# Two-layer block mixing mLSTM, local attention, GLA, cross-attention and feed-forward layers

A Trainium2 kernel in raw Bass, and a series of changes to it. Each change is traced through the code, then its result is given.

Each of the `DEPTH` = 2 layers normalises its activations, projects them with weights streamed through a three-slot ring, mixes tokens by mLSTM, neighbourhood attention and gated linear attention, and then applies cross-attention and a gated feed-forward layer. The sync engine loads weight units, the scalar engine splits off `whi`, the vector engine computes `wlo`, and the tensor engine multiplies into eight PSUM banks. `EVENTS` lists in one order every bank fill and every weight unit's last use, and the tensor engine raises `te_done` once per entry, so `DONE` and `USED` turn a name into a count to wait for. The engine that empties a bank raises `drained["A"]` or `drained["D"]`, and `DRAIN` gives each job's place in that engine's order. Before it fills a bank the tensor engine calls `free`, which uses `before` to find the bank's previous job and waits until that job is drained; `turn` makes the same waits itself for its four banks.

## The inputs

The reference program's inputs, by name, type and shape:

~~~text
x: float32 [1, 256, 1024]
mem: float32 [1, 256, 1024]
mix_norm_g: float32 [2, 1024]
w_in: float32 [2, 1024, 3512]
ml_conv_w: float32 [2, 3, 768]
ml_conv_b: float32 [2, 768]
ml_gate_b: float32 [2, 4, 6]
ml_norm_g: float32 [2, 384]
na_rpb: float32 [2, 5, 15, 31]
gla_a_w2: float32 [2, 2, 16, 160]
gla_a_b: float32 [2, 2, 160]
gla_norm_g: float32 [2, 320]
w_out: float32 [2, 1024, 1024]
xattn_norm_g: float32 [2, 1024]
mem_norm_g: float32 [2, 1024]
w_xq: float32 [2, 1024, 1024]
w_xk: float32 [2, 1024, 1024]
w_xv: float32 [2, 1024, 1024]
w_xo: float32 [2, 1024, 1024]
ffn_norm_g: float32 [2, 1024]
w_up: float32 [2, 1024, 5632]
ffn_conv_w: float32 [2, 3, 2816]
ffn_conv_b: float32 [2, 2816]
w_down: float32 [2, 2816, 1024]
final_norm_g: float32 [1024]
~~~

## The kernel

This version passes the check below. Parts that the changes do not touch are left out, as marked.

~~~python
from contextlib import ExitStack
import concourse.bass as bass
from concourse import mybir
F32 = mybir.dt.float32
F32R = mybir.dt.float32r
ALU = mybir.AluOpType
ACT = mybir.ActivationFunctionType
AX = mybir.AxisListType
P = 128
DM, T, DEPTH = 1024, 256, 2
GW, DH = 64, 64
MLH, NAH, GLH = 6, 5, 5
ML, NA, GK, GV = MLH * DH, NAH * DH, GLH * 32, GLH * DH
TT, KT = T // P, DM // P
RANK, LG = 16, 64
NCH = T // LG
XH, XD = 4, 256
FF = 2816
NP = FF // 256
EPS = 1e-6
NEG = -1e30
C_V, C_O, C_G = 2 * ML, 3 * ML, 4 * ML
C_NQ = C_G + 4 * MLH
C_NK, C_NV = C_NQ + NA, C_NQ + 2 * NA
C_GQ = C_NQ + 3 * NA
C_GK = C_GQ + GK
C_GV = C_GK + GK
C_GG = C_GV + GV
C_GA = C_GG + GV
COLS = C_GA + 2 * RANK
def stream():
    def fm(m, *columns):
        return (m, 0, KT, columns)
    def tm(m, c, n):
        return [(m, k, 4, ((c, n),)) for k in (0, 4)]
    u = [fm("w_in", (C_G, 32), (C_GQ + P, 32), (C_GK + P, 32), (C_GA, 32)), fm("w_in", (C_NQ + 256, DH), (C_NK + 256, DH))]
    u += [fm("w_in", (256 * i, 256)) for i in range(3)]
    u += tm("w_in", C_V, ML)
# ... lines 39 to 50 left out
    u.append(("w_down", 2 * NP - 2, 2, ((0, DM),)))
    return u
UNITS = stream()
U = len(UNITS)
WCOLS = [sum(n for _, n in cols) for _, _, _, cols in UNITS]
SIZE = [nk * w for (_, _, nk, _), w in zip(UNITS, WCOLS)]
RING = 3
UW = 2048
assert U % RING == 0
U_V, U_XV, U_WO, U_XQ, U_XO, U_FF = 5, 23, 27, 31, 35, 39
ML_FILL = ((7, ("nq",), (7,)), (8, ("nk",), (6,)), (9, ("gq",), (7,)), (10, ("gk",), (6,)),
           (11, ("nv0", "nv1"), (7, 6)), (13, ("gv0", "gv1"), (7, 6)))
NA_FILL = ((15, ("o0", "o1"), (7, 6)), (17, ("gg0", "gg1"), (7, 6)), (19, ("xk0",), (3,)), (20, ("xk1",), (7,)),
           (21, ("xk2",), (6,)), (22, ("xk3",), (7,)), None)
WIDTH = {"nv0": NA, "gv0": GV, "o0": ML, "gg0": GV}
def unit_a(p):
    return U_FF if p == 0 else U_FF + 2 + 3 * (p - 1)
def unit_d(p):
    return U - 1 if p == NP - 1 else U_FF + 4 + 3 * p
LANDS, SLOT_DMAS = [], [0] * RING
for _u in range(U):
    SLOT_DMAS[_u % RING] += len(UNITS[_u][3])
    LANDS.append(SLOT_DMAS[_u % RING])
def events():
    j = []
    def job(name, bank, by, unit=None):
        j.append((name, bank, by, unit))
    def tm(unit, names, banks, by):
        j.append((None, None, None, unit))
        job(names[0], banks[0], by)
        job(names[1], banks[1], by, unit + 1)
    def fill(f):
        if f and len(f[1]) == 2:
            tm(f[0], f[1], f[2], "A")
        elif f:
            job(f[1][0], f[2][0], "A", f[0])
    job("par", 7, "D")
    for i in range(4):
        job(f"n1_{i}", i, "D")
    job("mix", 4, "A", 0)
    job("nqk4", 5, "A", 1)
    job("gp", 6, "D")
    job("z0", 0, "A")
    job("z1", 1, "A")
    job("qk0", 7, "D", 2)
    job("qk1", 2, "D", 3)
    job("qk2", 3, "D", 4)
    tm(U_V, ("v0", "v1"), (4, 5), "A")
    job("gt", 6, "D")
    for h in range(MLH + 1):
        if h < MLH:
            job(f"mlb{h}", 2 + h % 2, "D")
        if h:
            job(f"mlo{h - 1}", 4 + (h - 1) % 2, "A")
        if h < MLH and h % 2 == 0:
            job(f"mls{h}", 0, "D")
            job(f"mls{h + 1}", 1, "D")
        if h < MLH:
            fill(ML_FILL[h])
    for h in range(NAH + 2):
        if 1 <= h <= NAH:
            job(f"nat{h - 1}", 2 + (h - 1) % 2, "A")
        if h >= 2:
            job(f"nao{h - 2}", 4 + (h - 2) % 2, "D")
        if h == 2:
            for i in range(4):
                job(f"mt_{i}", (5, 7, 2, 1)[i], "D")
        if h < NAH:
            job(f"nas{h}", h % 2, "A")
        fill(NA_FILL[h])
    job("kt0", 5, "D")
    job("kt1", 6, "D")
    for n, b in (("ga", 0), ("kv", 4)):
        for i in range(4):
            job(f"{n}{i}", b + i, "D")
    tm(U_XV, ("xv0_0", "xv0_1"), (0, 1), "A")
    for i in range(4):
        job(f"go{i}", 2 + i, "A")
    tm(U_XV + 2, ("xv1_0", "xv1_1"), (6, 7), "A")
    for i in range(4):
        job(f"mx_{i}", i, "D")
    for n in range(2):
        tm(U_WO + 2 * n, (f"wo{n}_0", f"wo{n}_1"), (4 + 2 * n, 5 + 2 * n), "D")
    for i in range(4):
        job(f"n2_{i}", i, "D")
    for i in range(4):
        job(f"xq{i}", 4 + i, "A", U_XQ + i)
    for n, b, by in (("xs", 0, "A"), ("xt", 4, "A"), ("xo_", 0, "D")):
        for i in range(XH):
            job(f"{n}{i}", b + i, by)
    for n in range(2):
        tm(U_XO + 2 * n, (f"xw{n}_0", f"xw{n}_1"), (4 + 2 * n, 5 + 2 * n), "D")
    for i in range(4):
        job(f"n3_{i}", i, "D")
    for p in range(NP + 1):
        if p < NP:
            job(f"fa{p}", 4 + 2 * (p % 2), "D", unit_a(p))
            job(f"fg{p}", 5 + 2 * (p % 2), "D", unit_a(p) + 1)
        if 0 < p < NP:
            j.append((None, None, None, unit_d(p - 1)))
    for i in range(4):
        job(f"fd{i}", i, "D", U - 1 if i == 3 else None)
    return j
EVENTS = events()
NE = len(EVENTS)
JOBS = [(n, b, d) for n, b, d, _ in EVENTS if n]
NJ = len(JOBS)
DONE = {n: i + 1 for i, (n, _, _, _) in enumerate(EVENTS) if n}
USED = {u: i + 1 for i, (_, _, _, u) in enumerate(EVENTS) if u is not None}
assert len(USED) == U
DRAINS = {e: [n for n, _, d in JOBS if d == e] for e in "AD"}
for _h in range(1, MLH, 2):
    DRAINS["D"].remove(f"mls{_h}")
    DRAINS["D"].insert(DRAINS["D"].index(f"mlb{_h}") + 1, f"mls{_h}")
DRAIN = {n: (e, i + 1) for e in "AD" for i, n in enumerate(DRAINS[e])}
BANK = {n: b for n, b, _ in JOBS}
def before(name):
    i = [n for n, _, _ in JOBS].index(name)
    for k in range(1, NJ + 1):
        n, b, _ = JOBS[(i - k) % NJ]
        if b == BANK[name]:
            return n, k > i
R_MIX, R_XN, R_MN, R_FN, R_MG = 0, 8, 16, 24, 32
R_CW, R_CB, R_GB = 40, 58, 64
RA = 68
RB_W, RB_B, RB = 0, 66, 88
ARENA = 7960
CHAIN = 512
def build(nc, a, out):
    with ExitStack() as ctx:
        def sb(name, shape, dt=F32):
            return ctx.enter_context(nc.sbuf_tensor(name, shape, dt))
        def sem(name):
            return ctx.enter_context(nc.semaphore(name))
        raw = sb("raw", [P, RING, UW])
        whi = sb("whi", [P, RING, UW], F32R)
        wlo = sb("wlo", [P, RING, UW], F32R)
        h = sb("h", [P, TT, DM])
# ... lines 189 to 202 left out
        mlm = sb("mlm", [P, 2, T])
        glm = sb("glm", [P, 2, TT, LG])
        bdm = sb("bdm", [P, 4, DH])
        reset = sb("reset", [P, 2 * T])
        win = sb("win", [P, GW])
# ... lines 208 to 215 left out
        with ExitStack() as early:
            qk = early.enter_context(nc.sbuf_tensor("qk", [P, 6, T], F32))
            naq = early.enter_context(nc.sbuf_tensor("naq", [P, 3, T], F32))
# ... lines 219 to 221 left out
        nak = sb("nak", [P, 3, T])
        mv = sb("mv", [P, TT, MLH, DH + 1])
        eo = sb("eo", [P, TT, ML])
        nav = sb("nav", [P, TT, NA])
        gv = sb("gv", [P, TT, GV])
        gg = sb("gg", [P, TT, GV])
        eg = sb("eg", [P, TT, GV])
# ... lines 229 to 236 left out
        gt = sb("gt", [P, TT, 2, 64])
        em = sb("em", [P, TT, 2, MLH])
        den = sb("den", [P, TT * 2 * MLH])
        hs = sb("hs", [P, 32])
        arena = sb("arena", [P, ARENA])
        used = [0]
        def carve(*shape, at=None, dt=None):
            n = 1
            for s in shape:
# ... lines 246 to 257 left out
        E = carve(2, 768, at=0)
        PT = carve(2, 768)
# ... lines 260 to 283 left out
        ps = [ctx.enter_context(nc.psum_tensor(f"bank{i}", [P, 512], F32)) for i in range(8)]
        def bank(name, *shape):
            v = ps[BANK[name]][:, :]
            if not shape:
                return v
            names = "abcd"[:len(shape)]
            return v.rearrange(f"p ({' '.join(names)}) -> p {' '.join(names)}", **dict(zip(names[1:], shape[1:])))
# ... lines 291 to 347 left out
        NPRM = len(prow) + 1 + 4
        def layer_base(pre, per, l, n):
            return l * per + (pre + n)
        def is_filled(eng, l, name):
            eng.wait_ge(te_done, layer_base(NE, NE, l, DONE[name]))
        def is_used(eng, l, u, back=False):
            eng.wait_ge(te_done, layer_base(0 if back else NE, NE, l, USED[u]))
        def slot_left(eng, l, u):
            is_used(eng, l, (u - RING) % U, u < RING)
        def is_drained(eng, l, name, back=False):
            e, i = DRAIN[name]
            n = len(DRAINS[e])
            eng.wait_ge(drained[e], layer_base(0 if back else n, n, l, i))
        def alone(eng):
            eng.sem_inc(waited, 1)
        block = ctx.enter_context(nc.Block())
        @block.sync
        def _(sp):
            for t in range(TT):
                sp.dma_start(h[:, t, :], a["x"][t * P:(t + 1) * P, :]).then_inc(tok_in, 16)
            with sp.Fori(0, DEPTH) as l:
# ... lines 369 to 372 left out
                def load(u):
                    sp.wait_ge(lo_done, layer_base(0, U, l, u + 1))
                    alone(sp)
                    m, k0, nk, cols = UNITS[u]
                    dst = raw[:, u % RING, 0:SIZE[u]].rearrange("p (k n) -> p k n", k=nk)
                    src = a[m][:, bass.ds(0, a[m].shape[1]), :].rearrange("l r c -> (l r) c")[bass.ds(row[m] + k0 * P, nk * P), :]
                    o = 0
                    for c, n in cols:
                        sp.dma_start(dst[:, :, o:o + n], src[:, c:c + n].rearrange("(k p) n -> p k n", p=P)).then_inc(landed[u % RING], 16)
                        o += n
                load(0)
                load(1)
                sp.wait_ge(const_ready, 1)
                sp.wait_ge(te_done, layer_base(0, NE, l, DONE["par"]))
                alone(sp)
                for tile, r, n, c, src in prow:
# ... lines 389 to 395 left out
                sp.wait_ge(te_done, layer_base(0, NE, l, DONE["z1"]))
                sp.wait_ge(drained["A"], layer_base(0, len(DRAINS["A"]), l, DRAIN["mix"][1]))
                alone(sp)
                sp.dma_start(gbias[:, :], a["ml_gate_b"][bass.ds(lay, 1)].rearrange("o g k -> (o g k)").rearrange("(g k) -> g k", k=1)
# ... lines 400 to 425 left out
            def step(ins):
                n[0] += 1
                ins.then_inc(pool_chain, 1)
                pool.wait_ge(pool_chain, n[0])
            def sel(v, op, fill, base, pat, cm):
                step(g.affine_select(out=v, in_=v, compare_op=op, fill=fill, base=base, pattern=pat, channel_multiplier=cm))
# ... lines 432 to 455 left out
        def _(pe):
# ... lines 457 to 461 left out
            with pe.Fori(0, DEPTH) as l:
                def free(name):
                    prev, back = before(name)
                    is_drained(pe, l, prev, back)
                def have(u):
                    pe.wait_ge(lo_done, layer_base(RING, U, l, u + 1))
                def split_mm(o, s_hi, s_lo, m_hi, m_lo, first, last):
                    mm(o, s_hi, m_hi, start=first, stop=False, skip_group_check=True)
                    mm(o, s_hi, m_lo, start=False, stop=False, skip_group_check=True)
                    return mm(o, s_lo, m_hi, start=False, stop=last, skip_group_check=True)
# ... lines 472 to 484 left out
                def tm_units(u, names, n, group=None):
                    for half in range(2):
                        have(u + half)
                        for t in range(TT):
                            if half == 0:
                                free(names[t])
                            hi = whi[:, (u + half) % RING, 0:4 * n].rearrange("p (k n) -> p k n", k=4)
                            lo = wlo[:, (u + half) % RING, 0:4 * n].rearrange("p (k n) -> p k n", k=4)
                            for k in range(4):
                                kk = 4 * half + k
                                if group and t == 0 and kk % 2 == 0:
                                    xt_ready(f"{group}_{kk // 2}")
                                s = slice(t * P, t * P + P)
                                last = split_mm(bank(names[t])[:, 0:n], xhi[:, kk, s], xlo[:, kk, s],
                                                hi[:, k, :], lo[:, k, :], kk == 0, kk == KT - 1)
                            if half or t:
                                last.then_inc(te_done, 1)
                def fill(f):
                    if f and len(f[1]) == 2:
                        tm_units(f[0], f[1], WIDTH[f[1][0]])
                    elif f:
                        fm_unit(f[0], f[1][0], "mt" if f[1][0] == "xk0" else None)
                def turn(group, src, first, between=None):
                    last_drain = {}
                    for i in range(4):
                        prev, back = before(f"{group}_{i}")
                        e, n = DRAIN[prev]
                        last_drain[e] = max(last_drain.get(e, (0, "", False)), (n, prev, back))
                    assert len({b for _, _, b in last_drain.values()}) == 1
                    for n, prev, back in last_drain.values():
                        is_drained(pe, l, prev, back)
                    for t in range(TT):
                        pe.wait_ge(xn_ready, layer_base(9, 9, l, first + t))
                        for k in range(KT):
                            last = mm(bank(f"{group}_{k // 2}", 2, T)[:, k % 2, t * P:(t + 1) * P],
                                      src[:, t, k * P:(k + 1) * P], dg[:, t, :], start=True, stop=True)
                            if t == TT - 1 and k % 2:
                                last.then_inc(te_done, 1)
                        if between and t == 0:
                            between()
                def xt_ready(name):
                    is_drained(pe, l, name)
                def parameters():
                    pe.wait_ge(prm_in, layer_base(0, 16 * NPRM, l, 16 * NPRM))
                    free("par")
                    nc.tensor.transpose(bank("par")[:, 0:RA], rowa[:, :], ident[0:RA, 0:RA])
                    nc.tensor.transpose(bank("par")[:, P:P + RB], rowb[:, :], ident[0:RB, 0:RB]).then_inc(te_done, 1)
                turn("n1", h, 1, parameters)
                fm_unit(0, "mix", "n1")
                fm_unit(1, "nqk4")
                pe.wait_ge(const_ready, 2)
                free("gp")
                is_drained(pe, l, "mix")
                mm(bank("gp")[0:64, 0:T], perm[:, 0, :], gsb[:, :], start=True, stop=True)
                mm(bank("gp")[0:64, T:2 * T], perm[:, 1, :], gsb[:, :], start=True, stop=True).then_inc(te_done, 1)
                pe.wait_ge(gate_in, layer_base(0, 16 * 3, l, 16 * 3))
                for z in range(2):
                    free(f"z{z}")
                    for d in range(2):
                        last = mm(bank(f"z{z}", 2, T)[:, d, :], w2[96:128, d, P * z:P * z + P], gaT[96:128, :], start=True, stop=True)
                    last.then_inc(te_done, 1)
                fm_unit(2, "qk0")
                fm_unit(3, "qk1")
                fm_unit(4, "qk2")
                tm_units(U_V, ("v0", "v1"), ML)
                free("gt")
                pe.wait_ge(scan_ready, layer_base(0, 1, l, 1))
                alone(pe)
                for t in range(TT):
                    nc.tensor.transpose(bank("gt", 4, P)[:, 2 * t, 0:64], gI[:, t * P:(t + 1) * P], ident[0:64, 0:64])
                    last = nc.tensor.transpose(bank("gt", 4, P)[:, 2 * t + 1, 0:64], gB[:, t * P:(t + 1) * P], ident[0:64, 0:64])
                last.then_inc(te_done, 1)
                pe.wait_ge(qk_ready, layer_base(0, 3, l, 3))
                for hh in range(MLH + 1):
                    if hh < MLH:
                        free(f"mlb{hh}")
                        for d in range(2):
                            q = 32 * d + hh
                            pick = unit_row[:, q:q + 1].broadcast_to([64, P])
                            mm(bank(f"mlb{hh}", 2, T)[:, d, :], pick, ghi[:, :], start=True, stop=False)
                            last = mm(bank(f"mlb{hh}", 2, T)[:, d, :], pick, glo[:, :], start=False, stop=True)
                        last.then_inc(te_done, 1)
                    if hh:
                        g = hh - 1
                        is_drained(pe, l, f"mls{g}")
                        free(f"mlo{g}")
                        w = PT[:, g % 2, :]
                        o = bank(f"mlo{g}")[:, 0:4 * 65].rearrange("p (t d e) -> p t d e", t=TT, d=2)
                        for t, d, src in ((0, 0, ((0, 0),)), (1, 0, ((0, 128), (1, 256))),
                                          (0, 1, ((0, 384), (1, 512))), (1, 1, ((1, 640),))):
                            for i, (jt, c) in enumerate(src):
                                last = mm(o[:, t, d, :], w[:, c:c + P], mv[:, jt, g, :], start=i == 0, stop=i == len(src) - 1)
                        last.then_inc(te_done, 1)
                    if hh < MLH and hh % 2 == 0:
                        free(f"mls{hh}")
                        free(f"mls{hh + 1}")
                        for jt in range(TT):
                            for x in range(2):
                                r, j = slice(64 * x, 64 * x + 64), hh // 2
                                last = mm(bank(f"mls{hh + x}", TT, T)[:, jt, :], qk[r, 3 + j, jt * P:(jt + 1) * P], qk[r, j, :],
                                          start=True, stop=True)
                                if jt:
                                    last.then_inc(te_done, 1)
                    if hh < MLH:
                        fill(ML_FILL[hh])
                pe.wait_ge(bias_ready, layer_base(0, 1, l, 1))
                is_drained(pe, l, "nk")
                for hh in range(NAH + 2):
                    if 1 <= hh <= NAH:
                        g = hh - 1
                        is_drained(pe, l, f"nas{g}")
                        free(f"nat{g}")
                        for t in range(TT):
                            for jt in range(TT):
                                last = nc.tensor.transpose(bank(f"nat{g}", TT, TT, P)[:, t, jt, :], np_[:, g % 2, t, jt * P:(jt + 1) * P], ident[:])
                        last.then_inc(te_done, 1)
                    if hh >= 2:
                        g = hh - 2
                        is_drained(pe, l, f"nat{g}")
                        free(f"nao{g}")
                        for t in range(TT):
                            for jt in range(TT):
                                last = mm(bank(f"nao{g}")[:, t * DH:(t + 1) * DH], npt[:, g % 2, t, jt, :],
                                          nav[:, jt, g * DH:(g + 1) * DH], start=jt == 0, stop=jt == 1)
                        last.then_inc(te_done, 1)
                    if hh == 2:
                        turn("mt", memn, 3)
                    if hh < NAH:
                        r, j = slice(64 * (hh % 2), 64 * (hh % 2) + 64), hh // 2
                        free(f"nas{hh}")
                        for t in range(TT):
                            o = bank(f"nas{hh}", TT, T)[:, t, :]
                            b = bt[:, hh, 2 - 2 * t:6 - 2 * t, :].rearrange("p a b -> p (a b)")
                            mm(o, flip[:], b, start=True, stop=False)
                            last = mm(o, naq[r, j, t * P:(t + 1) * P], nak[r, j, :], start=False, stop=True)
                        last.then_inc(te_done, 1)
                    fill(NA_FILL[hh])
                pe.wait_ge(qd_ready, layer_base(0, 1, l, 1))
                free("kt0")
                free("kt1")
                for d in range(2):
                    for t in range(TT):
                        last = nc.tensor.transpose(bank("kt0", 2, TT, P)[:, d, t, :], b4[:, d * 2, t * P:(t + 1) * P], ident[:])
                last.then_inc(te_done, 1)
                for d in range(2):
                    for t in range(TT):
                        last = nc.tensor.transpose(bank("kt1", 4, P)[:, 2 * d + t, 0:32], b4[0:32, d * 2 + 1, t * P:(t + 1) * P], ident[0:32, 0:32])
                last.then_inc(te_done, 1)
                for i in range(4):
                    free(f"ga{i}")
                    for hh in ([0, 4] if i == 0 else [i]):
                        lane, r = (0, slice(32 * hh, 32 * hh + 32)) if hh < 4 else (1, slice(0, 32))
                        for d in range(2):
                            for c in range(NCH):
                                q = slice(64 * (c % 2), 64 * (c % 2) + 64)
                                cc = slice(c * LG, c * LG + LG)
                                last = mm(bank(f"ga{i}", 2, 2, TT, LG)[q, hh // 4, d, c // 2, :], b3[r, 2 * d + lane, cc], b2[r, 2 * d + lane, cc],
                                          start=True, stop=True, skip_group_check=True)
                    last.then_inc(te_done, 1)
                is_drained(pe, l, "kt1")
                for i in range(4):
                    free(f"kv{i}")
                def kv_wide(i, n, d, c):
                    q = slice(64 * (c % 2), 64 * (c % 2) + 64)
                    return mm(bank(f"kv{i}", 2, T)[:, n, :], ktx[q, d, c // 2, :], gv[q, c // 2, 0:256],
                              start=True, stop=True, skip_group_check=True)
                kv_wide(0, 0, 0, 0)
                kv_wide(1, 0, 0, 1)
                kv_wide(0, 1, 0, 2).then_inc(te_done, 1)
                kv_wide(1, 1, 1, 3).then_inc(te_done, 1)
                kv_wide(2, 0, 1, 2)
                kv_wide(3, 0, 1, 1)
                for n in range(3):
                    for i, (d, c) in ((2, ((0, 0), (0, 2), (1, 2))[n]), (3, ((0, 1), (1, 3), (1, 1))[n])):
                        q = slice(64 * (c % 2), 64 * (c % 2) + 64)
                        last = mm(bank(f"kv{i}")[0:32, 256 + n * 64:320 + n * 64], kty[q, d, c // 2, :], gv[q, c // 2, 256:320],
                                  start=True, stop=True, skip_group_check=True)
                        if n == 2:
                            last.then_inc(te_done, 1)
                tm_units(U_XV, ("xv0_0", "xv0_1"), 512)
                is_drained(pe, l, "ga3")
                pe.wait_ge(state_ready, layer_base(0, 1, l, 1))
                for i in range(4):
                    free(f"go{i}")
                def rows(c):
                    return slice(64 * (c % 2), 64 * (c % 2) + 64)
                def cols(c):
                    return slice(c * LG, c * LG + LG)
                carried = [(d, c, c if d == 0 else NCH - 1 - c) for d in range(2) for c in ((1, 2, 3), (0, 1, 2))[d]]
                begun = set()
                for d, c, n in carried:
                    mm(bank(f"go{c}")[rows(c), 0:256], b2[:, 2 * d, cols(c)], st[:, d, n - 1, 0:256],
                       start=c not in begun, stop=False, skip_group_check=True)
                    begun.add(c)
                for d, c, n in carried:
                    mm(bank(f"go{c}")[rows(c), 256:320], b2[0:32, 2 * d + 1, cols(c)], st[0:32, d, n - 1, 256:320],
                       start=False, stop=False, skip_group_check=True)
                for d in range(2):
                    for hh in range(GLH):
                        for c in range(NCH):
                            last = mm(bank(f"go{c}")[rows(c), hh * DH:(hh + 1) * DH], at[rows(c), hh, d, c // 2, :],
                                      gv[rows(c), c // 2, hh * DH:(hh + 1) * DH], start=False, stop=d == 1, skip_group_check=True)
                            if d == 1 and hh == GLH - 1:
                                last.then_inc(te_done, 1)
                tm_units(U_XV + 2, ("xv1_0", "xv1_1"), 512)
                pe.wait_ge(xn_ready, layer_base(9, 9, l, 5))
                for i in range(4):
                    free(f"mx_{i}")
                    for kk in range(2):
                        for t in range(TT):
                            last = nc.tensor.transpose(bank(f"mx_{i}", 2, T)[:, kk, t * P:(t + 1) * P],
                                                       tmb[:, t, (2 * i + kk) * P:(2 * i + kk + 1) * P], ident[:])
                    last.then_inc(te_done, 1)
                for n in range(2):
                    tm_units(U_WO + 2 * n, (f"wo{n}_0", f"wo{n}_1"), 512, None if n else "mx")
                turn("n2", h, 6)
                for i in range(4):
                    fm_unit(U_XQ + i, f"xq{i}", None if i else "n2")
                for hh in range(XH):
                    is_drained(pe, l, f"xq{hh}")
                    free(f"xs{hh}")
                    for t in range(TT):
                        for kk in range(2):
                            last = mm(bank(f"xs{hh}", TT, T)[:, t, :], xq[:, 2 * hh + kk, t * P:(t + 1) * P], xk[:, 2 * hh + kk, :],
                                      start=kk == 0, stop=kk == 1)
                    last.then_inc(te_done, 1)
                for hh in range(XH):
                    pe.wait_ge(xpn_ready, layer_base(0, XH, l, hh + 1))
                    free(f"xt{hh}")
                    for t in range(TT):
                        for jt in range(TT):
                            last = nc.tensor.transpose(bank(f"xt{hh}", TT, T)[:, jt, t * P:(t + 1) * P], xp[:, hh, t, jt * P:(jt + 1) * P], ident[:])
                    last.then_inc(te_done, 1)
                for hh in range(XH):
                    is_drained(pe, l, f"xt{hh}")
                    free(f"xo_{hh}")
                    for f in range(2):
                        for jt in range(TT):
                            last = mm(bank(f"xo_{hh}", 2, T)[:, f, :], xv[:, jt, hh * XD + f * P:hh * XD + (f + 1) * P], xpt[:, hh, jt, :],
                                      start=jt == 0, stop=jt == 1)
                    last.then_inc(te_done, 1)
                for n in range(2):
                    tm_units(U_XO + 2 * n, (f"xw{n}_0", f"xw{n}_1"), 512, None if n else "xo")
                turn("n3", h, 8)
                for p in range(NP + 1):
                    if p < NP:
                        fm_unit(unit_a(p), f"fa{p}", None if p else "n3")
                        fm_unit(unit_a(p) + 1, f"fg{p}")
                    if p:
# ... lines 734 to 739 left out
                        for n in range(2):
                            for t in range(TT):
                                if g == 0:
                                    free(f"fd{2 * n + t}")
                                for k in range(2):
                                    s = slice(t * P, t * P + P)
                                    last = split_mm(bank(f"fd{2 * n + t}"), fhi[:, g % 2, k, s], flo[:, g % 2, k, s],
                                                    hi[:, k, n * 512:(n + 1) * 512], lo[:, k, n * 512:(n + 1) * 512],
                                                    g == 0 and k == 0, g == NP - 1 and k == 1)
                                if g == NP - 1 or (n, t) == (1, 1):
                                    last.then_inc(te_done, 1)
        @block.scalar
        def _(act):
            A = nc.scalar.activation
            def square(src, n, t):
                c = slice(512 * n, 512 * n + 512)
                return A(tmb[:, t, c], src[:, t, c], ACT.Square, accum_out=ss[:, t, n:n + 1])
            def table(f):
                A(spare[:, :], eps[:, :], f)
            def mean_part(t):
                return A(ss[:, t, 0:1], ss[:, t, 0:1], ACT.Identity, scale=1.0 / DM, bias=eps[:, :])
            def root(t):
                return A(rt[:, t:t + 1], ss[:, t, 1:2], ACT.Sqrt, scale=1.0 / DM, bias=ss[:, t, 0:1])
            def rms(src, ready, link):
                for n in range(2):
                    for t in range(TT):
                        ready(n, t)
                        link(square(src, n, t))
                        if n:
                            root(t).then_inc(rstd_ready, 1)
                        else:
                            link(mean_part(t))
# ... lines 772 to 774 left out
            with act.Fori(0, DEPTH) as l:
                chain = [0]
                def link(ins):
                    chain[0] += 1
                    ins.then_inc(act_chain, 1)
                    act.wait_ge(act_chain, layer_base(0, CHAIN, l, chain[0]))
                nhi = [0]
                def split_hi(upto):
                    while nhi[0] < min(upto, U):
                        u = nhi[0]
                        act.wait_ge(landed[u % RING], layer_base(0, 16 * SLOT_DMAS[u % RING], l, 16 * LANDS[u]))
                        slot_left(act, l, u)
                        n = SIZE[u]
                        A(whi[:, u % RING, 0:n], raw[:, u % RING, 0:n], ACT.Copy).then_inc(hi_done, 1)
                        nhi[0] += 1
                def turned(group, gcol, n=4):
                    for i in range(n):
                        is_filled(act, l, f"{group}_{i}")
                        for kk in range(2):
                            k = 2 * i + kk
                            last = A(xhi[:, k, :], bank(f"{group}_{i}", 2, T)[:, kk, :], ACT.Copy, scale=pcol[:, gcol + k:gcol + k + 1])
                        last.then_inc(xhi_ready, 1)
                def drain(ins):
                    ins.then_inc(drained["A"], 1)
                def fill(f):
                    if not f:
                        return
                    for i, nm in enumerate(f[1]):
                        split_hi(f[0] + i + 3)
                        is_filled(act, l, nm)
                        b = bank(nm)
                        b2T = bank(nm, 2, T)
                        t = int(nm[-1]) if len(f[1]) == 2 else 0
                        if nm == "gq":
                            drain(A(gq[:, 0, :], b2T[:, 0, :], ACT.Copy, scale=32 ** -0.5))
                        elif nm == "gk":
                            drain(A(gk[:, 0, :], b2T[:, 0, :], ACT.Copy))
                        elif nm == "nq":
                            drain(A(naq[:, 0:2, :], b2T, ACT.Copy, scale=DH ** -0.5))
                        elif nm == "nk":
                            drain(A(nak[:, 0:2, :], b2T, ACT.Copy))
                        elif nm[:2] == "xk":
                            j = int(nm[2])
                            drain(A(xk[:, 2 * j:2 * j + 2, :], b2T, ACT.Copy))
                        elif nm[0] == "o":
                            drain(A(eo[:, t, :], b[:, 0:ML], ACT.Tanh, scale=0.5))
                        elif nm[:2] == "gg":
                            A(gg[:, t, :], b[:, 0:GV], ACT.Copy)
                            drain(A(eg[:, t, :], b[:, 0:GV], ACT.Tanh, scale=0.5))
                        else:
                            drain(A((nav if nm[:2] == "nv" else gv)[:, t, :], b[:, 0:GV], ACT.Copy))
# ... lines 826 to 868 left out
                for i in range(3):
                    is_drained(act, l, f"qk{i}")
                    A(qe[:, 2 * i:2 * i + 2, :], qk[:, 2 * i:2 * i + 2, :], ACT.Tanh, scale=0.5).then_inc(tanh_ready, 1)
                for t in range(TT):
                    split_hi(U_V + t + 3)
# ... lines 874 to 909 left out
                def head_root(v, i):
                    act.wait_ge(hsum_ready, layer_base(0, 2, l, i))
                    A(v, v, ACT.Sqrt, scale=1.0 / DH, bias=eps[:, :]).then_inc(hroot_ready, 1)
                head_root(hs[:, 0:12], 1)
                for t in range(TT):
# ... lines 915 to 929 left out
                def added(name, u):
                    def ready(n, t):
                        split_hi(u + min(2 * n + t + 3, 5))
                        is_drained(act, l, f"{name}{n}_{t}")
                    return ready
# ... lines 935 to 973 left out
            def end_link(ins):
                n_end[0] += 1
                ins.then_inc(act_end, 1)
                act.wait_ge(act_end, n_end[0])
# ... lines 978 to 980 left out
        def _(dve):
            V = nc.vector
# ... lines 983 to 986 left out
            with dve.Fori(0, DEPTH) as l:
                chain = [0]
                def link(ins):
                    chain[0] += 1
                    ins.then_inc(dve_chain, 1)
                    dve.wait_ge(dve_chain, layer_base(0, CHAIN, l, chain[0]))
                nlo = [0]
                def split_lo(upto):
                    while nlo[0] < min(upto, U):
                        u = nlo[0]
                        dve.wait_ge(hi_done, layer_base(0, U, l, u + 1))
                        n = SIZE[u]
                        tt(wlo[:, u % RING, 0:n], raw[:, u % RING, 0:n], whi[:, u % RING, 0:n], ALU.subtract).then_inc(lo_done, 1)
                        nlo[0] += 1
                def drain(ins):
                    ins.then_inc(drained["D"], 1)
                def normed(i):
                    for t in range(TT):
                        dve.wait_ge(rstd_ready, layer_base(0, 8, l, 2 * i + t + 1))
                        link(V.reciprocal(rt[:, t:t + 1], rt[:, t:t + 1]))
                        ts(dg[:, t, :], ident[:], rt[:, t:t + 1], None, ALU.mult).then_inc(xn_ready, 1)
                xh = [0]
                def turned(group, gcol):
                    for i in range(4):
                        xh[0] += 1
                        dve.wait_ge(xhi_ready, layer_base(0, 24, l, xh[0]))
                        for kk in range(2):
                            k = 2 * i + kk
                            last = stt(xlo[:, k, :], bank(f"{group}_{i}", 2, T)[:, kk, :], pcol[:, gcol + k:gcol + k + 1], xhi[:, k, :],
                                       ALU.mult, ALU.subtract)
                        drain(last)
                def residual(name, u):
                    for n in range(2):
                        for t in range(TT):
                            split_lo(u + min(2 * n + t + 3, 5))
                            is_filled(dve, l, f"{name}{n}_{t}")
                            hh = h[:, t, n * 512:(n + 1) * 512]
                            last = tt(hh, hh, bank(f"{name}{n}_{t}"), ALU.add)
                            drain(last)
                    is_drained(dve, l, f"{name}1_1")
# ... lines 1027 to 1069 left out
                for i in range(3):
                    dve.wait_ge(tanh_ready, layer_base(0, 3, l, i + 1))
                    y = qk[:, 2 * i:2 * i + 2, :]
                    stt(y, qe[:, 2 * i:2 * i + 2, :], 1.0, y, ALU.add, ALU.mult).then_inc(qk_ready, 1)
                split_lo(8)
                is_filled(dve, l, "gt")
                V.tensor_copy(gt[:].rearrange("p t k c -> p (t k) c"), bank("gt", 4, P)[:, :, 0:64]).then_inc(drained["D"], 1)
                is_drained(dve, l, "gt")
                for hh in range(MLH):
# ... lines 1079 to 1081 left out
                    def aj(t, d):
                        return gt[:, t, 0, 32 * d + hh:32 * d + hh + 1]
# ... lines 1084 to 1088 left out
                    if hh == 4:
                        dve.wait_ge(bt_in, layer_base(0, 16 * 2 * NAH, l, 16 * 2 * NAH))
                        bv = bt[:].rearrange("p a b c -> p (a b) c")
                        tt(bv, bv, win[:].rearrange("p (o c) -> p o c", o=1).broadcast_to([P, 6 * NAH, GW]), ALU.min).then_inc(bias_ready, 1)
                    dve.wait_ge(e_ready, layer_base(0, MLH, l, hh + 1))
                    is_filled(dve, l, f"mls{hh}")
                    s = bank(f"mls{hh}", TT, T)
# ... lines 1096 to 1100 left out
                    if hh == 0:
# ... lines 1102 to 1105 left out
                        V.tensor_tensor_scan(bc[:, 0:512], reset[:], la[:, 0:512], 0.0, ALU.mult, ALU.add)
                        V.tensor_tensor_scan(bc[:, 1023:511:-1], reset[:], la[:, 1023:511:-1], 0.0, ALU.mult, ALU.add).then_inc(bc_ready, 1)
                    split_lo(ML_FILL[hh][0] + 2 + len(ML_FILL[hh][1]))
                def head_squares(v, squares, n, nh):
                    link(tt(squares, v, v, ALU.mult))
                    V.reduce_sum(hs[:, n:n + 2 * nh].rearrange("p (t h) -> p t h", t=TT), squares, AX.X).then_inc(hsum_ready, 1)
                def scaled(v, n, c, width, gate, i, gain):
                    dve.wait_ge(hroot_ready, layer_base(0, 2, l, i))
                    nh = width // DH
                    s = hs[:, n:n + 2 * nh]
                    link(V.reciprocal(s, s))
                    link(ts(s, s, 0.5, None, ALU.mult))
                    s = s.rearrange("p (t h o) -> p t h o", t=TT, o=1)
                    for t in range(TT):
                        ins = tt(v[:, t], v[:, t], s[:, t].broadcast_to([P, nh, DH]), ALU.mult)
                    link(ins)
                    return stt(tmb[:, :, c:c + width], gate[:], gain, v.rearrange("p t h d -> p t (h d)"), ALU.add, ALU.mult)
                for hh in range(NAH + 2):
# ... lines 1124 to 1134 left out
                    if hh < NAH:
                        is_filled(dve, l, f"nas{hh}")
                        V.tensor_reduce(nmax[:, 2 * hh:2 * hh + 2], bank(f"nas{hh}", TT, T), AX.X, ALU.max, negate=True).then_inc(nmax_ready, 1)
                    if hh == 1:
                        normed(1)
# ... lines 1140 to 1216 left out
                for hh in range(XH + 1):
                    if hh < XH:
                        is_filled(dve, l, f"xs{hh}")
                        V.tensor_reduce(nmax[:, 2 * hh:2 * hh + 2], bank(f"xs{hh}", TT, T), AX.X, ALU.max, negate=True).then_inc(xmax_ready, 1)
                    if hh:
                        g = hh - 1
# ... lines 1223 to 1267 left out
_INS = ["x", "mem", "mix_norm_g", "w_in", "ml_conv_w", "ml_conv_b", "ml_gate_b", "ml_norm_g", "na_rpb", "gla_a_w2",
        "gla_a_b", "gla_norm_g", "w_out", "xattn_norm_g", "mem_norm_g", "w_xq", "w_xk", "w_xv", "w_xo", "ffn_norm_g",
        "w_up", "ffn_conv_w", "ffn_conv_b", "w_down", "final_norm_g"]
def kernel(**inputs):
# ... lines 1272 to 1276 left out
    for name in _INS:
# ... lines 1278 to 1281 left out
        aps[name] = nc.dram_tensor(f"in_{name}", v.shape, mybir.dt.from_np(v.dtype), kind="ExternalInput").ap()
    out = nc.dram_tensor("out", (T, DM), F32, kind="ExternalOutput").ap()
# ... lines 1284 to 1287 left out
~~~

## The check

Each version is built for the chip and then run in the instruction-level simulator with its race detector on. The run must end, and the outputs must be finite and agree with the reference within bounds. A version can fail by a data race (a PSUM bank conflict among them), a semaphore race, a deadlock, NaN or inf, wrong values, a read of memory that it has not written, or a refusal by the build. The simulator fills memory that was never written with NaN and refuses most reads of bytes that still belong to an earlier tile.

## Change 1, to the kernel above

~~~diff
--- before.py
+++ after.py
@@ -665,27 +665,24 @@
                 is_drained(pe, l, "ga3")
                 pe.wait_ge(state_ready, layer_base(0, 1, l, 1))
                 for i in range(4):
+                    t, par = i // 2, i % 2
+                    c = 2 * t + par
+                    q = slice(64 * par, 64 * par + 64)
+                    cc = slice(c * LG, c * LG + LG)
                     free(f"go{i}")
-                def rows(c):
-                    return slice(64 * (c % 2), 64 * (c % 2) + 64)
-                def cols(c):
-                    return slice(c * LG, c * LG + LG)
-                carried = [(d, c, c if d == 0 else NCH - 1 - c) for d in range(2) for c in ((1, 2, 3), (0, 1, 2))[d]]
-                begun = set()
-                for d, c, n in carried:
-                    mm(bank(f"go{c}")[rows(c), 0:256], b2[:, 2 * d, cols(c)], st[:, d, n - 1, 0:256],
-                       start=c not in begun, stop=False, skip_group_check=True)
-                    begun.add(c)
-                for d, c, n in carried:
-                    mm(bank(f"go{c}")[rows(c), 256:320], b2[0:32, 2 * d + 1, cols(c)], st[0:32, d, n - 1, 256:320],
-                       start=False, stop=False, skip_group_check=True)
-                for d in range(2):
-                    for hh in range(GLH):
-                        for c in range(NCH):
-                            last = mm(bank(f"go{c}")[rows(c), hh * DH:(hh + 1) * DH], at[rows(c), hh, d, c // 2, :],
-                                      gv[rows(c), c // 2, hh * DH:(hh + 1) * DH], start=False, stop=d == 1, skip_group_check=True)
-                            if d == 1 and hh == GLH - 1:
-                                last.then_inc(te_done, 1)
+                    o = bank(f"go{i}")
+                    first = True
+                    for d in range(2):
+                        n = c if d == 0 else NCH - 1 - c
+                        if n:
+                            mm(o[q, 0:256], b2[:, 2 * d, cc], st[:, d, n - 1, 0:256], start=first, stop=False, skip_group_check=True)
+                            mm(o[q, 256:320], b2[0:32, 2 * d + 1, cc], st[0:32, d, n - 1, 256:320], start=False, stop=False, skip_group_check=True)
+                            first = False
+                    for d in range(2):
+                        for hh in range(GLH):
+                            last = mm(o[q, hh * DH:(hh + 1) * DH], at[q, hh, d, t, :], gv[q, t, hh * DH:(hh + 1) * DH],
+                                      start=False, stop=d == 1, skip_group_check=True)
+                    last.then_inc(te_done, 1)
                 tm_units(U_XV + 2, ("xv1_0", "xv1_1"), 512)
                 pe.wait_ge(xn_ready, layer_base(9, 9, l, 5))
                 for i in range(4):
~~~

The change computes the `go` banks one chunk at a time, with each bank's `free`, carried-state products, `at` products and `te_done` increment together, where earlier the chunks were interleaved. Two things are to be checked: whether `start=first` is true on exactly the first matmul into each bank, and whether columns 256:320, first written with `start=False`, meet cleared written-bits in the rows `q`.

For `go{i}` the chunk is c = i, and n is c for d = 0 and 3 - c for d = 1. Chunk 0 skips d = 0 and starts at d = 1 with n = 3; chunks 1 and 2 start at d = 0 and continue at d = 1; chunk 3 has only d = 0. `first` is True until the first 0:256 matmul and False from then on, so each bank gets exactly one `start=True`, on its first product.

That matmul writes rows `q`, which are two whole 32-partition quadrants. The PSUM page of the Trainium skill says such a start clears the written-bits of the whole 2 KiB bank over the quadrants written. Columns 256:320 therefore meet clear bits and are overwritten; a second direction, where there is one, adds, and all ten `at` products add onto columns 0:320 already written.

`free` looks back to `ga2`, `ga3`, `kv0` and `kv1`, all filled earlier. The single `te_done` increment follows the last `at` product of each bank, in the order `go0` to `go3` that `EVENTS` lists.

Verdict: it passes the check.

Result: the version passed the check.

## Change 2, on top of change 1

~~~diff
--- before.py
+++ after.py
@@ -100,11 +100,9 @@
     for h in range(MLH + 1):
         if h < MLH:
             job(f"mlb{h}", 2 + h % 2, "D")
+            job(f"mls{h}", h % 2, "D")
         if h:
             job(f"mlo{h - 1}", 4 + (h - 1) % 2, "A")
-        if h < MLH and h % 2 == 0:
-            job(f"mls{h}", 0, "D")
-            job(f"mls{h + 1}", 1, "D")
         if h < MLH:
             fill(ML_FILL[h])
     for h in range(NAH + 2):
@@ -125,7 +123,7 @@
             job(f"{n}{i}", b + i, "D")
     tm(U_XV, ("xv0_0", "xv0_1"), (0, 1), "A")
     for i in range(4):
-        job(f"go{i}", 2 + i, "A")
+        job(f"go{i}", (2, 3, 0, 1)[i], "A")
     tm(U_XV + 2, ("xv1_0", "xv1_1"), (6, 7), "A")
     for i in range(4):
         job(f"mx_{i}", i, "D")
@@ -159,9 +157,6 @@
 USED = {u: i + 1 for i, (_, _, _, u) in enumerate(EVENTS) if u is not None}
 assert len(USED) == U
 DRAINS = {e: [n for n, _, d in JOBS if d == e] for e in "AD"}
-for _h in range(1, MLH, 2):
-    DRAINS["D"].remove(f"mls{_h}")
-    DRAINS["D"].insert(DRAINS["D"].index(f"mlb{_h}") + 1, f"mls{_h}")
 DRAIN = {n: (e, i + 1) for e in "AD" for i, n in enumerate(DRAINS[e])}
 BANK = {n: b for n, b, _ in JOBS}
 def before(name):
@@ -564,6 +559,11 @@
                             mm(bank(f"mlb{hh}", 2, T)[:, d, :], pick, ghi[:, :], start=True, stop=False)
                             last = mm(bank(f"mlb{hh}", 2, T)[:, d, :], pick, glo[:, :], start=False, stop=True)
                         last.then_inc(te_done, 1)
+                        r, j = slice(64 * (hh % 2), 64 * (hh % 2) + 64), hh // 2
+                        free(f"mls{hh}")
+                        for jt in range(TT):
+                            last = mm(bank(f"mls{hh}", TT, T)[:, jt, :], qk[r, 3 + j, jt * P:(jt + 1) * P], qk[r, j, :], start=True, stop=True)
+                        last.then_inc(te_done, 1)
                     if hh:
                         g = hh - 1
                         is_drained(pe, l, f"mls{g}")
@@ -575,16 +575,6 @@
                             for i, (jt, c) in enumerate(src):
                                 last = mm(o[:, t, d, :], w[:, c:c + P], mv[:, jt, g, :], start=i == 0, stop=i == len(src) - 1)
                         last.then_inc(te_done, 1)
-                    if hh < MLH and hh % 2 == 0:
-                        free(f"mls{hh}")
-                        free(f"mls{hh + 1}")
-                        for jt in range(TT):
-                            for x in range(2):
-                                r, j = slice(64 * x, 64 * x + 64), hh // 2
-                                last = mm(bank(f"mls{hh + x}", TT, T)[:, jt, :], qk[r, 3 + j, jt * P:(jt + 1) * P], qk[r, j, :],
-                                          start=True, stop=True)
-                                if jt:
-                                    last.then_inc(te_done, 1)
                     if hh < MLH:
                         fill(ML_FILL[hh])
                 pe.wait_ge(bias_ready, layer_base(0, 1, l, 1))
~~~

The change issues each head's `mls` matmuls right after its `mlb`, instead of in pairs, drops the reordering of `DRAINS["D"]`, and moves `go2` and `go3` to banks 0 and 1. Two things are to be checked: whether `EVENTS` and `DRAINS["D"]` match the order in which the engines signal each head, and whether `free` holds `go2` and `go3` until `xv0_0` and `xv0_1` are drained.

`events()` now gives trip h as `mlb`, `mls`, the `mlo` of head h - 1, then the fill. The tensor engine's trip has the same order, with one increment on `last` after both `jt` of `mls`. The `JOBS` order makes `DRAINS["D"]` run `gt` (10), `mlb0`, `mls0`, `mlb1`, `mls1` (14), the head-by-head order of the vector loop, so the wait before `mlo1` is still 14. Slot h % 2 of `PT` is also safe: its last reader, `mlo` of head h - 2, is issued in trip h - 1, ahead of the `mls` the vector engine awaits for head h.

`BANK` puts `go2` on bank 0 and `go3` on bank 1, where the preceding jobs are `xv0_0` and `xv0_1`. `before` returns those names with `back` False, so `free` waits on their counts in `drained["A"]`. Both are filled ahead of the `go` loop and stand before `go0` in `DRAINS["A"]`, so the wait closes no circle. `mx_0` and `mx_1` then look back to `go2` and `go3`, and `wo0_0` and `wo0_1` to `kv0` and `kv1`.

Verdict: it passes the check.

Result: the version passed the check.

## Change 3, on top of change 2

~~~diff
--- before.py
+++ after.py
@@ -123,7 +123,7 @@
             job(f"{n}{i}", b + i, "D")
     tm(U_XV, ("xv0_0", "xv0_1"), (0, 1), "A")
     for i in range(4):
-        job(f"go{i}", (2, 3, 0, 1)[i], "A")
+        job(f"go{i}", 2 + i, "A")
     tm(U_XV + 2, ("xv1_0", "xv1_1"), (6, 7), "A")
     for i in range(4):
         job(f"mx_{i}", i, "D")
@@ -632,25 +632,19 @@
                                           start=True, stop=True, skip_group_check=True)
                     last.then_inc(te_done, 1)
                 is_drained(pe, l, "kt1")
-                for i in range(4):
+                for i, lst in enumerate((((0, 0), (0, 2)), ((0, 1), (1, 3)), ((1, 2),), ((1, 1),))):
                     free(f"kv{i}")
-                def kv_wide(i, n, d, c):
-                    q = slice(64 * (c % 2), 64 * (c % 2) + 64)
-                    return mm(bank(f"kv{i}", 2, T)[:, n, :], ktx[q, d, c // 2, :], gv[q, c // 2, 0:256],
-                              start=True, stop=True, skip_group_check=True)
-                kv_wide(0, 0, 0, 0)
-                kv_wide(1, 0, 0, 1)
-                kv_wide(0, 1, 0, 2).then_inc(te_done, 1)
-                kv_wide(1, 1, 1, 3).then_inc(te_done, 1)
-                kv_wide(2, 0, 1, 2)
-                kv_wide(3, 0, 1, 1)
-                for n in range(3):
-                    for i, (d, c) in ((2, ((0, 0), (0, 2), (1, 2))[n]), (3, ((0, 1), (1, 3), (1, 1))[n])):
+                    n = 0
+                    for d, c in lst:
                         q = slice(64 * (c % 2), 64 * (c % 2) + 64)
-                        last = mm(bank(f"kv{i}")[0:32, 256 + n * 64:320 + n * 64], kty[q, d, c // 2, :], gv[q, c // 2, 256:320],
-                                  start=True, stop=True, skip_group_check=True)
-                        if n == 2:
-                            last.then_inc(te_done, 1)
+                        last = mm(bank(f"kv{i}", 2, T)[:, n, :], ktx[q, d, c // 2, :], gv[q, c // 2, 0:256], start=True, stop=True, skip_group_check=True)
+                        n += 1
+                    if i >= 2:
+                        for n, (d, c) in enumerate((((0, 0), (0, 2), (1, 2)), ((0, 1), (1, 3), (1, 1)))[i - 2]):
+                            q = slice(64 * (c % 2), 64 * (c % 2) + 64)
+                            last = mm(bank(f"kv{i}")[0:32, 256 + n * 64:320 + n * 64], kty[q, d, c // 2, :], gv[q, c // 2, 256:320],
+                                      start=True, stop=True, skip_group_check=True)
+                    last.then_inc(te_done, 1)
                 tm_units(U_XV, ("xv0_0", "xv0_1"), 512)
                 is_drained(pe, l, "ga3")
                 pe.wait_ge(state_ready, layer_base(0, 1, l, 1))
~~~

The change returns `go0` to `go3` to banks 2 to 5 and gathers the `kv` matmuls into one loop that frees, fills and signals each bank in turn. Two things are to be checked: whether `free` holds `go2` and `go3` until `kv0` and `kv1` are drained, and whether the `kv` loop raises `te_done` once per bank, after that bank's last product and in `EVENTS` order.

With `job(f"go{i}", 2 + i, "A")`, bank 4 holds `kv0`, then `go2`, then `wo0_0`; bank 5 holds `kv1`, `go3`, `wo0_1`. `before("go2")` therefore returns `kv0` and `before("go3")` returns `kv1`, both of this layer, and `free` waits for their places in `drained["D"]`. `o = bank(f"go{i}")` takes its bank from the same `JOBS`, so the wait and the writes concern one bank. `go0` and `go1` look back to `ga2` and `ga3`. Banks 0 and 1 pass from `xv0_0` and `xv0_1` to `mx_0` and `mx_1`, whose `free` waits on the scalar engine's drains.

In the `kv` loop, `last` after the inner loops is the second wide product for `kv0` and `kv1`, and the third narrow product for `kv2` and `kv3`. One `then_inc` per trip gives four increments in the order 0 to 3, as `EVENTS` lists them, and matmuls complete in program order. The (d, c) pairs are those the removed `kv_wide` calls and narrow loop held, on disjoint columns, each with `start=True, stop=True`, so gathering them alters no sum.

Verdict: it passes the check.

Result: the version passed the check.

## Change 4, to the kernel above

~~~diff
--- before.py
+++ after.py
@@ -100,11 +100,9 @@
     for h in range(MLH + 1):
         if h < MLH:
             job(f"mlb{h}", 2 + h % 2, "D")
+            job(f"mls{h}", h % 2, "D")
         if h:
             job(f"mlo{h - 1}", 4 + (h - 1) % 2, "A")
-        if h < MLH and h % 2 == 0:
-            job(f"mls{h}", 0, "D")
-            job(f"mls{h + 1}", 1, "D")
         if h < MLH:
             fill(ML_FILL[h])
     for h in range(NAH + 2):
~~~

The change lists each head's `mls` job right after its `mlb` in `events()`, and leaves the tensor engine's code and the reordering of `DRAINS["D"]` as they are. Two things are to be checked: whether `te_done` reaches `DONE["nq"]` only after the `nq` matmuls have filled bank 7, and whether it reaches `DONE["mls2"]` only after the `mls2` matmuls have filled bank 0.

Up to `gt` the list has 17 entries. `EVENTS` now continues `mlb0` 18, `mls0` 19, `nq` 20, `mlb1` 21. The tensor engine's trip hh = 0 still issues both heads of the pair and increments for each, so it raises 18 for `mlb0`, 19 for `mls0`, 20 for `mls1` and 21 for `nq`. The scalar engine's `is_filled(act, l, nm)` for `nq` is thus satisfied at 20, when `mls1` is done. Then `A(naq[:, 0:2, :], b2T, ACT.Copy, scale=DH ** -0.5)` reads bank 7 while the matmuls that fill it for `nq` are still ahead of or in the array. No wait orders the two engines on that bank, and the PSUM page of the Trainium skill makes such an overlap a hardware error.

`mls2` is wrong in the same way: its `DONE` is 26, but trip hh = 2 raises 25 for `mlb2`, 26 for `mlo1` and 27 for `mls2`. The vector engine would read bank 0 too soon. That count comes two trips later, so the `nq` read of bank 7 is the first met.

Verdict: it fails with a data race.

Result: the version failed with a data race.

~~~text
PsumBankConflict: PSUM bank conflict (core 0): Activation READ(bank7) and the earlier PE WRITE(bank7) both use PSUM bank 7, partitions 0-31, and nothing orders them: the earlier instruction is PE instruction #310 and engine Activation is only synchronized with PE instructions through #276. Two engines may not access one 2048-byte PSUM bank within the same 32-partition quadrant at the same time, reads included and whether or not their bytes overlap (here partitions 0-127 on PE and 0-127 on Activation): the bank is one single-ported RAM per partition and the hardware does not arbitrate. On trn2 the NEFF runs to completion and NRT reports TRAINIUM_NC_ERROR_TYPE_PSUM_COLLISION (NRT_EXEC_COMPLETED_WITH_ERR, code 1004), a colliding read can return corrupted data and a colliding Activation or DVE write is mostly dropped; measured for every pairing of a PE write, an Activation read or write and a DVE read or write in one block, clean across quadrants and across banks. Order the two with a semaphore wait, or put them on different banks. (neuron-cc's scheduler fences such pairs, in a pass concourse does not run; Tile serializes the accesses to each PSUM bank.)
[cut]
~~~

## Change 5, on top of change 2

~~~diff
--- before.py
+++ after.py
@@ -157,6 +157,9 @@
 USED = {u: i + 1 for i, (_, _, _, u) in enumerate(EVENTS) if u is not None}
 assert len(USED) == U
 DRAINS = {e: [n for n, _, d in JOBS if d == e] for e in "AD"}
+for _h in range(1, MLH, 2):
+    DRAINS["D"].remove(f"mls{_h}")
+    DRAINS["D"].insert(DRAINS["D"].index(f"mlb{_h}") + 1, f"mls{_h}")
 DRAIN = {n: (e, i + 1) for e in "AD" for i, n in enumerate(DRAINS[e])}
 BANK = {n: b for n, b, _ in JOBS}
 def before(name):
@@ -632,25 +635,19 @@
                                           start=True, stop=True, skip_group_check=True)
                     last.then_inc(te_done, 1)
                 is_drained(pe, l, "kt1")
-                for i in range(4):
+                for i, lst in enumerate((((0, 0), (0, 2)), ((0, 1), (1, 3)), ((1, 2),), ((1, 1),))):
                     free(f"kv{i}")
-                def kv_wide(i, n, d, c):
-                    q = slice(64 * (c % 2), 64 * (c % 2) + 64)
-                    return mm(bank(f"kv{i}", 2, T)[:, n, :], ktx[q, d, c // 2, :], gv[q, c // 2, 0:256],
-                              start=True, stop=True, skip_group_check=True)
-                kv_wide(0, 0, 0, 0)
-                kv_wide(1, 0, 0, 1)
-                kv_wide(0, 1, 0, 2).then_inc(te_done, 1)
-                kv_wide(1, 1, 1, 3).then_inc(te_done, 1)
-                kv_wide(2, 0, 1, 2)
-                kv_wide(3, 0, 1, 1)
-                for n in range(3):
-                    for i, (d, c) in ((2, ((0, 0), (0, 2), (1, 2))[n]), (3, ((0, 1), (1, 3), (1, 1))[n])):
+                    n = 0
+                    for d, c in lst:
                         q = slice(64 * (c % 2), 64 * (c % 2) + 64)
-                        last = mm(bank(f"kv{i}")[0:32, 256 + n * 64:320 + n * 64], kty[q, d, c // 2, :], gv[q, c // 2, 256:320],
-                                  start=True, stop=True, skip_group_check=True)
-                        if n == 2:
-                            last.then_inc(te_done, 1)
+                        last = mm(bank(f"kv{i}", 2, T)[:, n, :], ktx[q, d, c // 2, :], gv[q, c // 2, 0:256], start=True, stop=True, skip_group_check=True)
+                        n += 1
+                    if i >= 2:
+                        for n, (d, c) in enumerate((((0, 0), (0, 2), (1, 2)), ((0, 1), (1, 3), (1, 1)))[i - 2]):
+                            q = slice(64 * (c % 2), 64 * (c % 2) + 64)
+                            last = mm(bank(f"kv{i}")[0:32, 256 + n * 64:320 + n * 64], kty[q, d, c // 2, :], gv[q, c // 2, 256:320],
+                                      start=True, stop=True, skip_group_check=True)
+                    last.then_inc(te_done, 1)
                 tm_units(U_XV, ("xv0_0", "xv0_1"), 512)
                 is_drained(pe, l, "ga3")
                 pe.wait_ge(state_ready, layer_base(0, 1, l, 1))
~~~

The change restores the loop that places each odd `mls` after its `mlb` in `DRAINS["D"]`, and gathers the `kv` matmuls into one loop that handles each bank in turn. Two things are to be checked: whether `DRAINS["D"]` matches the order in which the vector engine raises `drained["D"]`, and whether each `kv` bank's `te_done` increment follows all its products and keeps `EVENTS` order.

In the version it starts from, `events()` lists `mlb` and `mls` of one head side by side, so `DRAINS["D"]` runs `gt` (10), `mlb0` (11), `mls0` (12), `mlb1` (13), `mls1` (14). For `_h` = 1 the restored loop removes `mls1` and inserts it directly behind `mlb1`, at place 14 once more; 3 and 5 go alike. Every `DRAIN` number is thus unaltered, and the order is that of the vector loop, which finishes head hh in trip hh: the wait before `mlo1` asks for 14, reached once `mls1` has been used.

In the `kv` loop each trip ends with one `last.then_inc(te_done, 1)`, on the second wide product for `kv0` and `kv1` and on the third 64-column product for `kv2` and `kv3`. Program order is completion order for matmuls, so the counts rise as `kv0` to `kv3`, the order of `EVENTS`. Wide outputs are columns 0:256 and 256:512, narrow ones 256:448 in three pieces; the (d, c) pairs are those of the removed calls, and each product stands alone with `start=True, stop=True`.

Verdict: it passes the check.

Result: the version passed the check.
